# A change to a kernel

A Trainium2 kernel in Tile for eight cores. Each change is traced through the code before it is run; then its result is given, and at the end why.

## The inputs

From the reference program:

~~~python
D_MODEL = 1024
BATCH = 1
SEQ = 1024
DEPTH = 1
DEC_BATCH = 1
DEC_SEQ = 512
PAST_LEN = 128
MIX_WIDTH = D_MODEL
MLA_HEADS = 8
QK_NOPE = 64
QK_ROPE = 32
V_HEAD = 64
MLA_WIDTH = MLA_HEADS * V_HEAD
Q_LORA = 256
KV_LORA = 256
FNET_GROUPS = 4
FNET_WIDTH = MIX_WIDTH - MLA_WIDTH
FNET_GROUP_DIM = FNET_WIDTH // FNET_GROUPS
IN_COLS = Q_LORA + KV_LORA + QK_ROPE + FNET_WIDTH
D_FF = 2816
CONV_W = 3
ROPE_THETA = 10000.0
RMS_EPS = 1e-6
Q_BLOCK = 128
ATTN_SCALE = 1.0 / math.sqrt(QK_NOPE + QK_ROPE)
kernel_name = "hybrid_mla_fnet_convffn_encoder"
_drawn_inputs = setup_float32
def setup_float32(seed: int = 0) -> dict:
    key = jax.random.key(0)
    ks = jax.random.split(key, 20)
    f32 = jnp.float32
    def nrm(k, shape, fan_in):
        return jax.random.normal(k, shape, f32) * (fan_in ** -0.5)
    def gain(k, dim):
        return 1.0 + 0.02 * jax.random.normal(k, (DEPTH, dim), f32)
    return {
        "x_prompt": jax.random.normal(ks[0], (BATCH, SEQ, D_MODEL), f32),
        "x_sample": jax.random.normal(ks[1], (DEC_BATCH, DEC_SEQ, D_MODEL), f32),
        "g_pre_mix": gain(ks[2], D_MODEL),
        "w_in": nrm(ks[3], (DEPTH, D_MODEL, IN_COLS), D_MODEL),
        "g_q": gain(ks[4], Q_LORA),
        "w_uq": nrm(ks[5], (DEPTH, Q_LORA, MLA_HEADS * (QK_NOPE + QK_ROPE)), Q_LORA),
        "g_kv": gain(ks[6], KV_LORA),
        "w_ukv": nrm(ks[7], (DEPTH, KV_LORA, MLA_HEADS * (QK_NOPE + V_HEAD)), KV_LORA),
        "w_fnet": nrm(ks[8], (DEPTH, FNET_GROUPS, FNET_GROUP_DIM, FNET_GROUP_DIM), FNET_GROUP_DIM),
        "w_out": nrm(ks[9], (DEPTH, MIX_WIDTH, D_MODEL), MIX_WIDTH),
        "g_post_mix": gain(ks[10], D_MODEL),
        "g_pre_ffn": gain(ks[11], D_MODEL),
        "w_gate": nrm(ks[12], (DEPTH, D_MODEL, D_FF), D_MODEL),
        "w_up": nrm(ks[13], (DEPTH, D_MODEL, D_FF), D_MODEL),
        "conv_w": nrm(ks[14], (DEPTH, CONV_W, D_FF), CONV_W),
        "conv_b": 0.01 * jax.random.normal(ks[15], (DEPTH, D_FF), f32),
        "w_down": nrm(ks[16], (DEPTH, D_FF, D_MODEL), D_FF),
        "g_post_ffn": gain(ks[17], D_MODEL),
    }
def setup_float32(seed=0):
    import zlib
    import numpy as np
    out = dict(_drawn_inputs(seed))
    spreads = {}
    factors = {'g_pre_mix': 3.33,
     'g_q': 8.0,
     'g_kv': 8.0,
     'g_post_mix': 3.536,
     'g_pre_ffn': 3.388,
     'conv_b': 22.834,
     'g_post_ffn': 17.762}
    for name, (base, spread) in spreads.items():
        noise = np.random.default_rng([zlib.crc32(name.encode()), seed]).standard_normal(out[name].shape)
        drawn = base * np.exp(spread * noise) if base else spread * noise
        out[name] = __import__('jax').numpy.asarray(drawn.astype(out[name].dtype))
    for name, factor in factors.items():
        out[name] = (out[name] * factor).astype(out[name].dtype)
    return out
def setup_inputs():
    return {k: jnp.asarray(v).astype(jnp.bfloat16) for k, v in setup_float32(0).items()}
~~~

## The kernel

This version passes the check below.

~~~python
import math
import ml_dtypes
import numpy as np
import concourse.bass as bass
from concourse import mybir
from concourse.libnrt import PhysicalAddress, get_dma_mask_from_physical, logical_to_physical_core_id
BF = mybir.dt.bfloat16
FH = mybir.dt.float16
F32 = mybir.dt.float32
ALU = mybir.AluOpType
AF = mybir.ActivationFunctionType
AX = mybir.AxisListType
ALL = ("core_a", "core_b", "hbm")
GROUPS = [list(range(8))]
EPS = 1e-6
NF = 22
MSCALE = 256.0
def input_shard_spec():
    return {
        "x_prompt": (None, ALL, None),
        "x_sample": (None, ALL, None),
        "w_uq": (None, None, ALL),
        "w_ukv": (None, None, ALL),
    }
def _tables():
    l = np.arange(128)
    a = 2 * np.pi * (np.outer(l, l) % 128) / 128
    sc = 1 / math.sqrt(128)
    ident = np.eye(128)
    cst = np.concatenate([ident, np.cos(a) * sc, -np.sin(a) * sc], 1).astype(np.float16)
    tp = np.zeros((8, 128, 8, 256), np.float16)
    ts = np.zeros((8, 128, 8, 128), np.float16)
    for r in range(8):
        k = np.arange(r * 128, r * 128 + 128)
        s = np.arange(1024).reshape(8, 128)
        a = 2 * np.pi * ((s[:, :, None] * k) % 1024) / 1024
        tp[r, :, :, :128] = (np.cos(a) / 32).transpose(1, 0, 2)
        tp[r, :, :, 128:] = (np.sin(a) / 32).transpose(1, 0, 2)
        k = np.arange(r * 64, r * 64 + 64)
        s = np.arange(512).reshape(8, 64)
        a = 2 * np.pi * ((s[:, :, None] * k) % 512) / 512
        for h in range(2):
            ts[r, h * 64 : h * 64 + 64, :, :64] = (np.cos(a) / math.sqrt(512)).transpose(1, 0, 2)
            ts[r, h * 64 : h * 64 + 64, :, 64:] = (np.sin(a) / math.sqrt(512)).transpose(1, 0, 2)
    tp = tp.reshape(8 * 128, 2048)
    ts = ts.reshape(8 * 128, 1024)
    pos = np.arange(1024, dtype=np.float32)
    inv = 10000.0 ** (-np.arange(0, 32, 2, dtype=np.float32) / 32)
    ang = (pos[:, None] * inv[None, :]).astype(np.float32).T
    c, s = np.cos(ang), np.sin(ang)
    rope = np.concatenate([c, c, -s, s], 0).astype(np.float16)
    rope_all = rope
    rope = np.concatenate([np.concatenate([rope[:, r * 128 : r * 128 + 128], rope[:, r * 64 : r * 64 + 64]], 1) for r in range(8)], 0)
    j = np.arange(128)
    pair = (j[:, None] % 64 == j[None, :] % 64).astype(np.float32)
    return cst, tp, ts, rope, pair, rope_all
def kernel(tc, ins, outs):
    nc = tc.nc
    cst, tp, ts, rope, pair, rope_all = _tables()
    d_cst = nc.inline_tensor(cst, "t_cst")
    d_tp = nc.inline_tensor(tp, "t_tp")
    d_ts = nc.inline_tensor(ts, "t_ts")
    d_rope = nc.inline_tensor(rope, "t_rope")
    d_rall = nc.inline_tensor(rope_all, "t_rall")
    d_pair = nc.inline_tensor(pair, "t_pair")
    pid = nc.partition_id()
    V, S, G, T, Y = nc.vector, nc.scalar, nc.gpsimd, nc.tensor, nc.sync
    x_p, x_s = ins["x_prompt"][0], ins["x_sample"][0]
    w_in, w_out = ins["w_in"][0], ins["w_out"][0]
    SYNC = mybir.DependencyInfo(mybir.DependencyClass.Sync, mybir.DependencyReason.DATA)
    def after(a, b):
        tc.add_manual_dep(a.ins, b.ins.name, SYNC, reason="gate")
    PEE, ACE, DVE, PLE = mybir.EngineType.PE, mybir.EngineType.Activation, mybir.EngineType.DVE, mybir.EngineType.Pool
    with (
        tc.sbuf_pool(name="keep", bufs=1) as keep,
        tc.psum_pool(name="ps", bufs=1) as pp,
    ):
        def b1(name):
            return pp.tile([128, 512], F32, name=name, tag="b1", bufs=3)
        def b2(name):
            return pp.tile([128, 1024], F32, name=name, tag="b2", bufs=2)
        def bo(name):
            return pp.tile([128, 512], F32, name=name, tag="po", bufs=1)
        xr = keep.tile([128, 3, 512], BF, name="xr")
        gT = keep.tile([128, 108], F32, name="gT")
        gpm2 = keep.tile([128, 512], BF, name="gpm2")
        gpf2 = keep.tile([128, 512], BF, name="gpf2")
        cs = keep.tile([128, 384], FH, name="cs")
        pr = keep.tile([128, 128], F32, name="pr")
        eps = keep.tile([128, 1], F32, name="eps")
        ident = cs[:, 0:128]
        T9 = keep.tile([128, 9, 192], FH, name="T9")
        fT = keep.tile([128, 4, 192], FH, name="fT")
        x1 = keep.tile([128, 3, 512], F32, name="x1")
        h2 = keep.tile([128, 8, 196], FH, name="h2")
        hsend = keep.tile([128, 32], FH, name="hsend")
        hall = keep.tile([128, 10, 32], FH, name="hall")
        act = keep.tile([128, NF, 194], BF, name="act")
        wo = keep.tile([128, 8, 1024], BF, name="wo")
        wup = keep.tile([128, 8, 2816], BF, name="wup")
        scr = keep.tile([128, 1024], BF, name="scr")
        st = keep.tile([128, 32], F32, name="st")
        wz = keep.tile([128, 512], BF, name="wz")
        def rstd(dst, ssq, n, p=128):
            S.activation(dst, ssq, AF.Ln, scale=1.0 / n, bias=eps[0:p, :])
            S.activation(dst, dst, AF.Exp, scale=-0.5)
        def warm(n, bank=bo):
            d = bank("warm")
            for _ in range(n):
                T.matmul(d[:, 0:512], wz[:, 0:128], wz[:], start=True, stop=True)
        with tc.sbuf_pool(name="early", bufs=1) as ea:
            xp = ea.tile([128, 1024], BF, name="xp")
            xs = ea.tile([64, 1024], BF, name="xs")
            win = ea.tile([128, 8, 1056], BF, name="win")
            gr = ea.tile([108, 128], BF, name="gr")
            wkr = ea.tile([128, 8, 64], BF, name="wkr")
            hT = ea.tile([128, 8, 192], FH, name="hT")
            lat = ea.tile([128, 4, 192], FH, name="lat")
            lqa = ea.tile([128, 8, 384], FH, name="lqa")
            lkv = ea.tile([128, 8, 384], FH, name="lkv")
            krs = ea.tile([128, 192], FH, name="krs")
            kall = ea.tile([128, 8, 192], FH, name="kall")
            qall = ea.tile([128, 8, 128], FH, name="qall")
            rpg = ea.tile([128, 1024], FH, name="rpg")
            ub = ea.tile([128, 768], FH, name="ub")
            uall = ea.tile([128, 8, 768], FH, name="uall")
            tpt = ea.tile([128, 8, 256], FH, name="tpt")
            tst = ea.tile([128, 8, 128], FH, name="tst")
            rpo = ea.tile([128, 192], FH, name="rpo")
            wq = ea.tile([128, 2, 128], BF, name="wq")
            wkv = ea.tile([128, 2, 128], BF, name="wkv")
            wf = ea.tile([128, 4, 128], BF, name="wf")
            M12 = ea.tile([128, 2, 512], FH, name="M12")
            qs = ea.tile([128, 512], FH, name="qs")
            ks = ea.tile([128, 512], FH, name="ks")
            va = ea.tile([128, 12, 65], FH, name="va")
            ones = ea.tile([128, 128], BF, name="ones")
            asrc = ea.tile([64, 8, 192], FH, name="asrc")
            GH = [ea.tile([128, 512], FH, name=f"GH{i}") for i in range(3)]
            sq = scr[:, 0:768].rearrange("p (a t) -> p a t", a=4)
            rsb = ea.tile([128, 2, 192], F32, name="rsb")
            xnp = ea.tile([128, 1024], FH, name="xnp")
            xns = ea.tile([64, 1024], FH, name="xns")
            idb = ea.tile([128, 128], BF, name="idb")
            gatet = ea.tile([128, 8], FH, name="gatet")
            rtk = ea.tile([128, 2, 192], FH, name="rtk")
            mx = ea.tile([128, 12], F32, name="mx")
            mh = ea.tile([128, 12], FH, name="mh")
            rc = ea.tile([128, 12], F32, name="rc")
            w3 = w_in.rearrange("(k p) n -> p k n", p=128)
            Y.dma_start(out=xp[:], in_=x_p)
            Y.dma_start(out=xs[:], in_=x_s)
            off = 0
            offs = {}
            Y.dma_start(out=cs[:], in_=d_cst[:, :])
            for n, cnt in (("g_pre_mix", 8), ("g_q", 2), ("g_kv", 2), ("g_pre_ffn", 8), ("conv_b", 22)):
                (Y if n == "g_pre_mix" else G).dma_start(out=gr[off : off + cnt, :], in_=ins[n][0].rearrange("(r c) -> r c", c=128))
                offs[n] = off
                off += cnt
            G.dma_start(out=gr[off : off + 66, :], in_=ins["conv_w"][0].rearrange("j (r c) -> (j r) c", c=128))
            offs["conv_w"] = off
            Y.dma_start(out=win[:, :, 256:544], in_=w3[:, :, 256:544])
            Y.dma_start(out=win[:, :, 0:256], in_=w3[:, :, 0:256])
            Y.dma_start(out=wkv[:], in_=ins["w_ukv"][0].rearrange("(c p) n -> p c n", p=128))
            Y.dma_start(out=wq[:, :, 0:96], in_=ins["w_uq"][0].rearrange("(c p) n -> p c n", p=128))
            Y.dma_start(out=rpo[64:128, :], in_=d_rope[bass.ds(pid * 64, 64), :])
            Y.dma_start(out=win[:, :, 544:1056], in_=w3[:, :, 544:1056])
            Y.dma_start(out=rpg[64:128, :], in_=d_rall[:, :])
            Y.dma_start(out=wf[:], in_=ins["w_fnet"][0].rearrange("g l d -> l g d"))
            with tc.manual_schedule(engines={PEE, ACE, DVE}):
                S.preload_act_table_set("natural_log_exp_and_others")
                V.memset(wz[:], 0.0)
                V.memset(eps[:], EPS)
                V.memset(ones[:], 1.0 / 256)
                G.memset(kall[96:128, :, :], MSCALE)
                G.memset(ks[96:128, :], MSCALE)
                G.memset(va[:, :, 64:65], 1.0)
                G.memset(act[:, :, 128:130], 0.0)
                G.memset(hall[:], 0.0)
                warm(10)
                S.activation(scr[:], xp[:], AF.Square, accum_out=st[:, 0:1])
                rstd(st[:, 0:1], st[:, 0:1], 1024)
                V.scalar_tensor_tensor(xns[:], xs[:], 1.0, xs[:], ALU.mult, ALU.mult, accum_out=st[0:64, 1:2])
                rstd(st[0:64, 1:2], st[0:64, 1:2], 1024, 64)
                V.tensor_copy(idb[:], ident)
                gps = b1("gps")
                gpsb = gps[:].bitcast(BF)
                V.tensor_scalar(xnp[:], xp[:], st[:, 0:1], None, ALU.mult)
                V.tensor_scalar(xns[:], xs[:], st[0:64, 1:2], None, ALU.mult)
                T.transpose(gpsb[:, 0:8], gr[0:8, :], idb[0:8, 0:8])
                V.tensor_copy(gT[:, 0:8], gpsb[:, 0:8])
                for xn, P, c0 in ((xnp, 128, 0), (xns, 64, 128)):
                    tps = b1("tps")
                    tv = tps[:].bitcast(FH).rearrange("p (k t) -> p k t", k=8)[:, :, 0:P]
                    for k in range(8):
                        T.transpose(tv[:, k, :], xn[:, k * 128 : (k + 1) * 128], cs[0:P, 0:P])
                    if P == 128:
                        V.tensor_tensor(hT[:, :, 0:128], tv, gT[:, 0:8].unsqueeze(2).to_broadcast([128, 8, 128]), ALU.mult)
                    else:
                        for k in range(4):
                            S.activation(hT[:, k, 128:192], tv[:, k, :], AF.Copy, scale=gT[:, k : k + 1])
                        V.tensor_tensor(hT[:, 4:8, 128:192], tv[:, 4:8, :], gT[:, 4:8].unsqueeze(2).to_broadcast([128, 4, 64]), ALU.mult)
                warm(4)
                G.tensor_copy(wkr[:, :, 0:32], win[:, :, 512:544])
                G.tensor_copy(wkr[:, :, 32:48], win[:, :, 528:544])
                G.tensor_copy(wkr[:, :, 48:64], win[:, :, 512:528])
                G.tensor_copy(wq[:, :, 96:112], wq[:, :, 80:96])
                G.tensor_copy(wq[:, :, 112:128], wq[:, :, 64:80])
                lps = {}
                def lat_mm(w, i):
                    if i == 0:
                        lps[w] = b1("pl")
                    for k in range(8):
                        T.matmul(lps[w][:, i * 192 : i * 192 + 192], win[:, k, (2 * w + i) * 128 : (2 * w + i) * 128 + 128],
                                 hT[:, k, :], start=k == 0, stop=k == 7)
                    if i == 1:
                        S.activation(sq[:, 2 * w : 2 * w + 2, :], lps[w][:, 0:384].rearrange("p (i t) -> p i t", i=2), AF.Square)
                def lat_norm(w):
                    ms = bo("ms")
                    for i in range(2):
                        T.matmul(ms[:, 0:192], ones[:], sq[:, 2 * w + i, :], start=i == 0, stop=i == 1)
                    rstd(rsb[:, w, :], ms[:, 0:192], 1)
                    for i in range(2):
                        V.scalar_tensor_tensor(lat[:, 2 * w + i, :], lps[w][:, i * 192 : i * 192 + 192],
                                               gT[:, 8 + 2 * w + i : 9 + 2 * w + i], rsb[:, w, :], ALU.mult, ALU.mult)
                gps1 = b1("gps1")
                gps1b = gps1[:].bitcast(BF)
                T.transpose(gps1b[:, 0:12], gr[0:12, :], idb[0:12, 0:12])
                V.tensor_copy(gT[:, 8:12], gps1b[:, 8:12])
            pTs, atk = {}, {}
            lkvv = lkv[:].rearrange("p r (c t) -> p r c t", c=2)
            lqav = lqa[:].rearrange("p r (c t) -> p r c t", c=2)
            def krope():
                pk = b1("pkr")
                for k in range(8):
                    T.matmul(pk[64:128, 0:192], wkr[:, k, :], hT[:, k, :], start=k == 0, stop=k == 7)
                V.tensor_tensor(rtk[64:128, 0, :], pk[64:128, 0:192], rpo[64:128, :], ALU.mult)
                V.tensor_tensor(krs[64:96, :], rtk[64:96, 0, :], rtk[96:128, 0, :], ALU.add)
            pus_ = {}
            def u_mm(k0, k1):
                if k0 == 0:
                    pus_["p"] = b2("pu")
                for k in range(k0, k1):
                    T.matmul(pus_["p"][:, 0:512], hT[:, k, 0:128], win[:, k, 544:1056], start=k == 0, stop=k == 7)
                if k1 == 8:
                    S.activation(ub[:, 0:512], pus_["p"][:, 0:512], AF.Copy)
            def us_mm():
                pus = b2("pus")
                for k in range(8):
                    for h in range(2):
                        T.matmul(pus[h * 64 : h * 64 + 64, 0:256], hT[:, k, 128:192],
                                 win[:, k, 544 + h * 256 : 800 + h * 256], start=k == 0, stop=k == 7)
                S.activation(ub[:, 512:768], pus[:, 0:256], AF.Copy)
            def gains():
                gps2 = b1("gps2")
                gps2b = gps2[:].bitcast(BF)
                T.transpose(gps2b[:, 0:108], gr[:], idb[0:108, 0:108])
                V.tensor_copy(gT[:, 12:108], gps2b[:, 12:108])
            def k_mm():
                pk = [b1("pkk"), b1("pkk")]
                for c in range(2):
                    for h in range(2):
                        T.matmul(pk[h][h * 64 : h * 64 + 64, :].rearrange("p (r t) -> p r t", r=4), wkv[:, c, 0:64],
                                 lkvv[:, h * 4 : h * 4 + 4, c, 0:128], start=c == 0, stop=c == 1)
                S.activation(kall[0:64, 0:4, 0:128], pk[0][0:64, :].rearrange("p (r t) -> p r t", r=4), AF.Copy)
                V.tensor_copy(kall[0:64, 4:8, 0:128], pk[1][64:128, :].rearrange("p (r t) -> p r t", r=4))
            def ks_mm():
                pk = b1("pks")
                for c in range(2):
                    T.matmul(pk[0:64, :].rearrange("p (r t) -> p r t", r=8), wkv[:, c, 0:64], lkvv[:, :, c, 128:192], start=c == 0, stop=c == 1)
                S.activation(ks[0:64, :], pk[0:64, :], AF.Copy)
            def v_mm():
                pvv = b2("pv")
                for r in range(8):
                    for c in range(2):
                        T.matmul(pvv[:, r * 64 : r * 64 + 64], lkvv[:, r, c, 0:128], wkv[:, c, 64:128], start=c == 0, stop=c == 1)
                S.activation(va[:, 0:8, 0:64], pvv[:, 0:512].rearrange("p (r d) -> p r d", r=8), AF.Copy)
            def vs_mm():
                pvv = b2("pvs")
                for r in range(8):
                    h = r % 2
                    for c in range(2):
                        T.matmul(pvv[h * 64 : h * 64 + 64, r // 2 * 64 : r // 2 * 64 + 64], lkvv[:, r, c, 128:192], wkv[:, c, 64:128],
                                 start=c == 0, stop=c == 1)
                S.activation(va[:, 8:12, 0:64], pvv[:, 0:256].rearrange("p (r d) -> p r d", r=4), AF.Copy)
            def q_mm(i):
                pn, pq = b1("pqn"), (bo if i == 1 else b1)("pqr")
                t = 8 if i == 2 else 4
                dst = qs if i == 2 else qall[:, 4 * i : 4 * i + 4, :].rearrange("p r t -> p (r t)")
                pos = slice(512 * (i % 2), 512 * (i % 2) + 512)
                for c in range(2):
                    rhs = lqav[:, :, c, 128:192] if i == 2 else lqav[:, 4 * i : 4 * i + 4, c, 0:128]
                    T.matmul(pq[64:128, :].rearrange("p (r t) -> p r t", r=t), wq[:, c, 64:128], rhs, start=c == 0, stop=c == 1)
                    T.matmul(pn[0:64, :].rearrange("p (r t) -> p r t", r=t), wq[:, c, 0:64], rhs, start=c == 0, stop=c == 1)
                rtq = ea.tile([128, 512], FH, name="rtq", bufs=3)
                if i == 0:
                    V.tensor_tensor(rtq[64:128, :], pq[64:128, :], rpg[64:128, pos], ALU.mult)
                    S.activation(dst[0:64, :], pn[0:64, :], AF.Copy)
                else:
                    qraw = ea.tile([128, 512], F32, name="qraw", bufs=2)
                    S.activation(qraw[64:128, :], pq[64:128, :], AF.Copy)
                    G.tensor_tensor(rtq[64:128, :], qraw[64:128, :], rpg[64:128, pos], ALU.mult)
                    S.activation(dst[0:64, :], pn[0:64, :], AF.Copy)
                qadd[i] = (dst[64:96, :], rtq)
            qadd = {}
            def q_add(i):
                dst, rtq = qadd[i]
                V.tensor_tensor(dst, rtq[64:96, :], rtq[96:128, :], ALU.add)
            def pass1(j):
                s1 = b2("s1")
                for h in range(2):
                    T.matmul(s1[:, h * 512 : h * 512 + 512].rearrange("p (r t) -> p r t", r=4), qall[0:96, j, :],
                             kall[0:96, h * 4 : h * 4 + 4, 0:128], start=True, stop=True)
                V.reduce_max(mx[:, j : j + 1], s1[:], AX.X)
            def pass1s(i):
                s1 = b2("s1s")
                for h in range(2):
                    T.matmul(s1[:, h * 512 : h * 512 + 512], qs[0:96, (2 * i + h) * 128 : (2 * i + h) * 128 + 128], ks[0:96, :], start=True, stop=True)
                V.reduce_max(mx[:, 8 + 2 * i : 10 + 2 * i], s1[:].rearrange("p (h k) -> p h k", h=2), AX.X)
            def m12():
                for i in range(2):
                    pm = b1("pm12")
                    T.matmul(pm[:], cs[:, 128 + i * 128 : 256 + i * 128], wf[:].rearrange("l g d -> l (g d)"), start=True, stop=True)
                    S.activation(M12[:, i, :], pm[:], AF.Copy)
            qn = lambda ch: 2 if ch < 4 else 4
            def mhs(ch):
                j = ch * 2
                V.tensor_scalar(mh[:, j : j + qn(ch)], mx[:, j : j + qn(ch)], -1.0 / MSCALE, None, ALU.mult)
            def maxrow(ch):
                pr96 = bo("pr96")
                for qt in range(qn(ch)):
                    T.matmul(pr96[96:97, qt * 128 : qt * 128 + 128], mh[:, ch * 2 + qt : ch * 2 + qt + 1], ident, start=True, stop=True, tile_position=(0, 96))
                if ch < 4:
                    S.activation(qall[96:97, 2 * ch : 2 * ch + 2, :], pr96[96:97, 0:256].rearrange("p (r t) -> p r t", r=2), AF.Copy)
                else:
                    S.activation(qs[96:97, :], pr96[96:97, :], AF.Copy)
            s2s = {}
            def pass2s_mm(i):
                s2s[i] = b2("s2s")
                for j in range(2):
                    kt = 2 * i + j
                    T.matmul(s2s[i][:, j * 512 : j * 512 + 512], ks[0:97, kt * 128 : kt * 128 + 128], qs[0:97, :], start=True, stop=True)
            def pass2s_exp(i):
                if i == 0:
                    pTs[4] = ea.tile([128, 4, 512], FH, name="pT", tag="pT", bufs=3)
                S.activation(pTs[4][:, 2 * i : 2 * i + 2, :].rearrange("p k q -> p (k q)"), s2s[i][:], AF.Exp, scale=1.0 / math.sqrt(96.0))
            def pass2(ch, i):
                if i == 0:
                    pTs[ch] = ea.tile([128, 8, 256], FH, name="pT", tag="pT", bufs=3)
                s2 = b1("s2")
                for j in range(2):
                    T.matmul(s2[:, j * 256 : j * 256 + 256].rearrange("p (r t) -> p r t", r=2), kall[0:97, 2 * i + j, 0:128],
                             qall[0:97, 2 * ch : 2 * ch + 2, :], start=True, stop=True)
                S.activation(pTs[ch][:, 2 * i : 2 * i + 2, :].rearrange("p k q -> p (k q)"), s2[:], AF.Exp, scale=1.0 / math.sqrt(96.0))
            def pv(ch):
                kn = 8 if ch < 4 else 4
                n = qn(ch)
                po = bo("po")
                for qt in range(n):
                    for kt in range(kn):
                        T.matmul(po[:, qt * 65 : qt * 65 + 65], pTs[ch][:, kt, qt * 128 : qt * 128 + 128],
                                 va[:, (8 if ch == 4 else 0) + kt, :], start=kt == 0, stop=kt == kn - 1)
                pov = po[:, 0 : n * 65].rearrange("p (q d) -> p q d", d=65)
                rcv = rc[:, ch * 2 : ch * 2 + n].unsqueeze(2)
                V.reciprocal(rcv, pov[:, :, 64:65])
                atk[ch] = ea.tile([128, n, 64], FH, name="atk", tag=f"atk{n}", bufs=6 - n)
                V.tensor_tensor(atk[ch][:], pov[:, :, 0:64], rcv.to_broadcast([128, n, 64]), ALU.mult)
            def tr(c0, c1):
                pt = bo("pt")
                tiles = [(ch, qt) for ch in range(c0, c1) for qt in range(qn(ch))]
                ptv = pt[0:64, 0 : len(tiles) * 64].bitcast(FH)
                for i, (ch, qt) in enumerate(tiles):
                    T.transpose(ptv[:, i * 128 : i * 128 + 128], atk[ch][:, qt, :], ident)
                if c0 == 2:
                    S.activation(asrc[:, 2 * c0 : 2 * c1, 0:128], ptv.rearrange("p (r t) -> p r t", t=128), AF.Copy)
                elif c0 < 4:
                    V.tensor_copy(asrc[:, 2 * c0 : 2 * c1, 0:128], ptv.rearrange("p (r t) -> p r t", t=128))
                else:
                    V.tensor_copy(asrc[:, :, 128:192], ptv.rearrange("p (r t) -> p r t", r=8))
            pgs = {}
            def fa(part, g0, g1):
                if g0 == 0:
                    pgs[part] = b1("pg")
                for g in range(g0, g1):
                    for r in range(8):
                        T.matmul(pgs[part][:, g * 128 : g * 128 + 128].rearrange("p (a t) -> p a t", a=2), uall[:, r, g * 128 : g * 128 + 128],
                                 tpt[:, r, :].rearrange("p (a t) -> p a t", a=2)[:, :, part * 64 : part * 64 + 64], start=r == 0, stop=r == 7)
            def fa_out(part):
                S.activation(GH[part][:], pgs[part][:, 0:512], AF.Copy)
            def fas(g):
                if g == 0:
                    pgs["s"] = b2("pgs")
                pg = pgs["s"]
                for r in range(8):
                    for h in range(2):
                        T.matmul(pg[:, h * 512 + g * 128 : h * 512 + g * 128 + 128], uall[h * 64 : h * 64 + 64, r, 512 + g * 128 : 640 + g * 128],
                                 tst[h * 64 : h * 64 + 64, r, :], start=r == 0, stop=r == 7)
            def fas_out():
                S.activation(GH[2][:].rearrange("p (h n) -> p h n", h=2), pgs["s"][:].rearrange("p (h n) -> p h n", h=2)[:, :, 0:256], AF.Copy)
            def fb(part):
                pf = (bo if part == 2 else b1)("pf")
                for g in range(4):
                    for i in range(2):
                        T.matmul(pf[:, g * 64 : g * 64 + 64], M12[:, i, g * 128 : g * 128 + 128], GH[part][:, g * 128 + i * 64 : g * 128 + i * 64 + 64],
                                 start=i == 0, stop=i == 1)
                V.tensor_copy(fT[:, :, part * 64 : part * 64 + 64], pf[:, 0:256].rearrange("p (g t) -> p g t", g=4))
            def a2a(c, d):
                with tc.collective(replica_groups=GROUPS, shared_outs=[T9[0:64, 1:9, c:d], T9[64:128, 0:8, c:d]], sems=1) as cc:
                    (rv,) = cc.sems
                    i1 = cc.remote_dma_broadcast_einops(T9[0:64, 1:9, c:d], asrc[:, :, c:d], remote_sem=rv, rearrange="R p S f -> S p R f")
                    i2 = cc.remote_dma_broadcast_einops(T9[64:128, 0:8, c:d], asrc[:, :, c:d], remote_sem=rv, rearrange="R p S f -> S p R f")
                    cc.wait_inc(rv, i1 + i2, acquire=[T9[:, :, c:d]])
            lh = lambda k, a, b: T9[:, 2 * k + 1, a:b] if k < 4 else fT[:, k - 4, a:b]
            A0 = (0, 64, 130)
            H0 = (1, 65, 131)
            gpre = gT[:, 12:20]
            def sq_sum(src, c):
                S.activation(scr[:, 0:512], src, AF.Square, accum_out=st[:, c : c + 1])
            def pair_sum(c, p2):
                T.matmul(p2, pr[:], st[:, c : c + 1], start=True, stop=True)
            pms, sbs, hns, tms = {}, {}, {}, {}
            def mix(g, k0, k1):
                if k0 == 0:
                    pms[g] = b1("pm")
                for k in range(k0, k1):
                    for h in range(2):
                        T.matmul(pms[g][h * 64 : h * 64 + 64, :], lh(k, g * 64, g * 64 + 64), wo[:, k, h * 512 : h * 512 + 512],
                                 start=k == 0, stop=k == 7)
            def sA(g):
                sq_sum(pms[g][:], 2 + 4 * g)
            def pA(g):
                sbs["a", g] = bo("sba")[:, 0:1]
                pair_sum(2 + 4 * g, sbs["a", g])
            def rA(g):
                rstd(st[:, 3 + 4 * g : 4 + 4 * g], sbs["a", g], 1024)
            def tA(g):
                tms[g] = ea.tile([128, 512], F32, name="tmp", bufs=2)
                V.tensor_tensor(tms[g][:], pms[g][:], gpm2[:], ALU.mult)
            def resid(g):
                V.scalar_tensor_tensor(x1[:, g, :], tms[g][:], st[:, 3 + 4 * g : 4 + 4 * g], xr[:, g, :], ALU.mult, ALU.add)
            def sB(g):
                sq_sum(x1[:, g, :], 4 + 4 * g)
            def pB(g):
                sbs["b", g] = bo("sbb")[:, 0:1]
                pair_sum(4 + 4 * g, sbs["b", g])
            def rB(g):
                rstd(st[:, 5 + 4 * g : 6 + 4 * g], sbs["b", g], 1024)
            def hnorm(g):
                hns[g] = ea.tile([128, 512], FH, name="hn", bufs=2)
                V.tensor_scalar(hns[g][:], x1[:, g, :], st[:, 5 + 4 * g : 6 + 4 * g], None, ALU.mult)
            def trans(g):
                if g == 0:
                    sbs["t"] = b2("sbt")
                tv = sbs["t"][:].bitcast(FH)[:, g * 512 : g * 512 + 512].rearrange("p (j h t) -> p j h t", j=4, h=2)
                for j in range(4):
                    T.transpose(tv[:, j].rearrange("p h t -> p (h t)"), hns[g][:, j * 128 : j * 128 + 128], ident)
                V.tensor_tensor(h2[:, :, H0[g] : H0[g] + 64].rearrange("p (h j) t -> p j h t", h=2), tv,
                                gpre.rearrange("p (h j) -> p j h", h=2).unsqueeze(3).to_broadcast([128, 4, 2, 64]), ALU.mult)
            pus2, pue = {}, {}
            def up(g, f0, f1):
                for f in range(f0, f1):
                    if f % 8 == 0:
                        pus2[g] = b1("pu2")
                    for k in range(8):
                        T.matmul(pus2[g][:, (f % 8) * 64 : (f % 8) * 64 + 64], wup[:, k, f * 128 : f * 128 + 128], h2[:, k, H0[g] : H0[g] + 64],
                                 start=k == 0, stop=k == 7)
                    pue[g, f // 8] = pus2[g]
            def upo(g, i):
                n = min(8, NF - 8 * i)
                S.activation(act[:, 8 * i : 8 * i + n, A0[g] : A0[g] + 64], pue[g, i][:, 0 : n * 64].rearrange("p (f t) -> p f t", t=64), AF.Copy)
            with tc.manual_schedule(engines={PEE, ACE, DVE, PLE}):
                with tc.collective(replica_groups=GROUPS, shared_outs=[lkv[:], kall[64:96, :, :], lqa[:], uall[:]], sems=4) as cc:
                    s_kv, s_kr, s_q, s_u = cc.sems
                    ag = "R p f -> S p R f"
                    lat_mm(1, 0)
                    lat_mm(1, 1)
                    lat_mm(0, 0)
                    lat_norm(1)
                    i_kv = cc.remote_dma_broadcast_einops(lkv[:], lat[:, 2:4, :].rearrange("p c t -> p (c t)"), remote_sem=s_kv, repeat=ag)
                    lat_mm(0, 1)
                    krope()
                    i_kr = cc.remote_dma_broadcast_einops(kall[64:96, :, :], krs[64:96, :], remote_sem=s_kr, repeat=ag)
                    lat_norm(0)
                    i_q = cc.remote_dma_broadcast_einops(lqa[:], lat[:, 0:2, :].rearrange("p c t -> p (c t)"), remote_sem=s_q, repeat=ag)
                    u_mm(0, 8)
                    us_mm()
                    i_u = cc.remote_dma_broadcast_einops(uall[:], ub[:], remote_sem=s_u, repeat=ag)
                    cc.wait_inc(s_kv, i_kv, acquire=[lkv[:]])
                    cc.wait_inc(s_kr, i_kr, acquire=[kall[64:96, :, :]])
                    G.tensor_copy(ks[64:96, :].rearrange("p (r t) -> p r t", r=8), kall[64:96, :, 128:192])
                    gains()
                    m12()
                    k_mm()
                    ks_mm()
                    v_mm()
                    vs_mm()
                    cc.wait_inc(s_q, i_q, acquire=[lqa[:]])
                    q_mm(0)
                    q_add(0)
                    q_mm(1)
                    q_mm(2)
                    warm(1, b2)
                    cc.wait_inc(s_u, i_u, acquire=[uall[:]])
                gate1 = G.tensor_copy(gatet[:, 0:1], uall[:, 7, 0:1])
                wup3 = ins["w_up"][0].rearrange("(k p) n -> p k n", p=128)
                after(Y.dma_start(out=tpt[:].rearrange("p r k -> p (r k)"), in_=d_tp[bass.ds(pid * 128, 128), :]), gate1)
                after(Y.dma_start(out=tst[:].rearrange("p r k -> p (r k)"), in_=d_ts[bass.ds(pid * 128, 128), :]), gate1)
                after(Y.dma_start(out=wo[:], in_=w_out.rearrange("(k p) n -> p k n", p=128)), gate1)
                gm = ins["g_post_mix"]
                gf = ins["g_post_ffn"]
                after(Y.dma_start(out=pr[:], in_=d_pair[:, :]), gate1)
                for h in range(2):
                    after(Y.dma_start(out=xr[h * 64 : h * 64 + 64, 0:2, :], in_=x_p[:, h * 512 : h * 512 + 512].rearrange("(g t) n -> t g n", t=64)), gate1)
                    after(Y.dma_start(out=xr[h * 64 : h * 64 + 64, 2, :], in_=x_s[:, h * 512 : h * 512 + 512]), gate1)
                    after(Y.dma_start(out=gpm2[h * 64 : h * 64 + 64, :], in_=gm[0:1, h * 512 : h * 512 + 512].to_broadcast([64, 512])), gate1)
                for c in range(2):
                    after(Y.dma_start(out=wup[:, :, c * 256 : c * 256 + 256], in_=wup3[:, :, c * 256 : c * 256 + 256]), gate1)
                pass1(0)
                pass1(1)
                mhs(0)
                q_add(1)
                warm(2)
                pass1(2)
                warm(2)
                maxrow(0)
                pass1(3)
                mhs(1)
                pass2(0, 0)
                pass2(0, 1)
                pass1(4)
                pass2(0, 2)
                pass2(0, 3)
                maxrow(1)
                pass1(5)
                mhs(2)
                pass2(1, 0)
                pass2(1, 1)
                pv(0)
                pass1(6)
                maxrow(2)
                pass2(1, 2)
                pass2(1, 3)
                pass1(7)
                mhs(3)
                pass2(2, 0)
                pass2(2, 1)
                pv(1)
                pass2(2, 2)
                pass2(2, 3)
                maxrow(3)
                q_add(2)
                pass1s(0)
                pass2(3, 0)
                pass2(3, 1)
                pv(2)
                pass2(3, 2)
                pass2(3, 3)
                tr(0, 2)
                fa(0, 0, 1)
                pv(3)
                pass1s(1)
                mhs(4)
                tr(2, 4)
                a2a(0, 128)
                gate2 = G.tensor_copy(gatet[:, 1:2], T9[:, 4, 0:1])
                wups = []
                def load_up(a, b, gate):
                    for c in range(a, b):
                        wups.append(Y.dma_start(out=wup[:, :, c * 256 : c * 256 + 256], in_=wup3[:, :, c * 256 : c * 256 + 256]))
                        after(wups[-1], wups[-4] if c > a + 2 else gate)
                load_up(2, 5, gate2)
                fa(0, 1, 3)
                maxrow(4)
                fa(0, 3, 4)
                fa_out(0)
                pass2s_mm(0)
                pass2s_exp(0)
                mix(0, 0, 4)
                fb(0)
                pass2s_mm(1)
                pass2s_exp(1)
                mix(0, 4, 8)
                sA(0)
                tA(0)
                fa(1, 0, 1)
                pv(4)
                pA(0)
                rA(0)
                fa(1, 1, 3)
                tr(4, 5)
                a2a(128, 192)
                gate3 = G.tensor_copy(gatet[:, 2:3], T9[:, 4, 128:129])
                load_up(5, 11, gate3)
                for h in range(2):
                    after(Y.dma_start(out=gpf2[h * 64 : h * 64 + 64, :], in_=gf[0:1, h * 512 : h * 512 + 512].to_broadcast([64, 512])), wups[-2])
                resid(0)
                fa(1, 3, 4)
                sB(0)
                fa_out(1)
                mix(1, 0, 4)
                pB(0)
                rB(0)
                fb(1)
                fas(0)
                mix(1, 4, 8)
                hnorm(0)
                sA(1)
                fas(1)
                fas_out()
                trans(0)
                tA(1)
                pA(1)
                rA(1)
                resid(1)
                mix(2, 0, 4)
                fb(2)
                up(0, 0, 2)
                sB(1)
                mix(2, 4, 8)
                pB(1)
                rB(1)
                sA(2)
                hnorm(1)
                up(0, 2, 6)
                tA(2)
                pA(2)
                rA(2)
                resid(2)
                up(0, 6, 8)
                upo(0, 0)
                trans(1)
                up(0, 8, 13)
                sB(2)
                pB(2)
                rB(2)
                hnorm(2)
                up(0, 13, 16)
                upo(0, 1)
                up(0, 16, NF)
                upo(0, 2)
                S.preload_act_table_set("gelu_apprx_tanh_and_others")
                trans(2)
                for g in (1, 2):
                    for i in range(3):
                        up(g, 8 * i, min(NF, 8 * i + 8))
                        upo(g, i)
        with tc.sbuf_pool(name="late", bufs=1, reuse_waits="tile") as la:
            wga = la.tile([128, 8, 2816], BF, name="wga")
            wga3 = ins["w_gate"][0].rearrange("(k p) n -> p k n", p=128)
            for c in range(11):
                wups.append(Y.dma_start(out=wga[:, :, c * 256 : c * 256 + 256], in_=wga3[:, :, c * 256 : c * 256 + 256]))
                after(wups[-1], wups[-4])
            wd = la.tile([128, NF, 1024], BF, name="wd")
            wd3 = ins["w_down"][0].rearrange("(f p) n -> p f n", p=128)
            for f in range(0, NF, 2):
                wups.append(Y.dma_start(out=wd[:, f : f + 2, :], in_=wd3[:, f : f + 2, :]))
                after(wups[-1], wups[-4])
            hs = hsend[:].rearrange("p (k e) -> p k e", e=4)
            for e, c in enumerate((1, 128, 131, 194)):
                G.tensor_copy(hs[:, :, e : e + 1], h2[:, :, c : c + 1])
            with tc.collective(replica_groups=GROUPS, shared_outs=[hall[:, 1:9, :]], sems=1) as cc:
                (rv,) = cc.sems
                inc = cc.remote_dma_broadcast_einops(hall[:, 1:9, :], hsend[:], remote_sem=rv, repeat="R p f -> S p R f")
                cc.wait_inc(rv, inc, acquire=[hall[:]])
            hv = hall[:].rearrange("p r (k e) -> p r k e", e=4)
            for c, d, e in ((0, 0, 1), (129, 2, 0), (130, 0, 3), (195, 2, 2)):
                V.tensor_copy(h2[:, :, c : c + 1], hv[:, bass.ds(pid + d, 1), :, e : e + 1].rearrange("p r k e -> p (r k) e"))
            cw = lambda j, f: gT[:, offs["conv_w"] + j * 22 + f : offs["conv_w"] + j * 22 + f + 1]
            cb = lambda f: gT[:, offs["conv_b"] + f : offs["conv_b"] + f + 1]
            o0 = outs[0][0].rearrange("(r g t) n -> g t r n", g=2, t=64)
            o1 = outs[1][0].rearrange("(r t) n -> t r n", t=64)
            cvs, ges = {}, {}
            def gate_a(f):
                pg2 = (bo if f % 4 == 3 else b1)("pg2")
                for k in range(8):
                    T.matmul(pg2[:, 0:196], wga[:, k, f * 128 : f * 128 + 128], h2[:, k, :], start=k == 0, stop=k == 7)
                cv = cvs[f] = la.tile([128, 194], F32, name="cv", bufs=3)
                S.activation(cv[:], pg2[:, 1:195], AF.Identity, scale=cw(1, f), bias=cb(f))
                V.scalar_tensor_tensor(cv[:], pg2[:, 0:194], cw(0, f), cv[:], ALU.mult, ALU.add)
                V.scalar_tensor_tensor(cv[:], pg2[:, 2:196], cw(2, f), cv[:], ALU.mult, ALU.add)
            def gate_b(f):
                ge = la.tile([128, 194], BF, name="ge", bufs=3)
                S.activation(ge[:], cvs[f][:], AF.Gelu_apprx_tanh)
                G.tensor_tensor(act[:, f, :], ge[:], act[:, f, :], ALU.mult)
            with tc.manual_schedule(engines={PEE, ACE, DVE}):
                for f in range(NF):
                    gate_a(f)
                    if f:
                        gate_b(f - 1)
                gate_b(NF - 1)
                S.preload_act_table_set("natural_log_exp_and_others")
                pds = {}
                def down(g, f0, f1):
                    if f0 == 0:
                        pds[g] = b2("pd")
                    for f in range(f0, f1):
                        for h in range(2):
                            T.matmul(pds[g][h * 64 : h * 64 + 64, 0:512], act[:, f, A0[g] : A0[g] + 64], wd[:, f, h * 512 : h * 512 + 512],
                                     start=f == 0, stop=f == NF - 1)
                def finish(g):
                    pd = pds[g]
                    tmp = la.tile([128, 512], F32, name="tmp", bufs=2)
                    yb = la.tile([128, 2, 256], BF, name="yb", bufs=3)
                    c = 14 + 2 * g
                    p2 = bo("p2")
                    sq_sum(pd[:, 0:512], c)
                    pair_sum(c, p2[:, 0:1])
                    rstd(st[:, c + 1 : c + 2], p2[:, 0:1], 1024)
                    ya = wup[:].rearrange("p k n -> p (k n)")[:, g * 4096 : g * 4096 + 4096].rearrange("p (c r n) -> p c r n", r=8, c=2)
                    V.tensor_tensor(tmp[:], pd[:, 0:512], gpf2[:], ALU.mult)
                    for i in range(2):
                        n = slice(i * 256, i * 256 + 256)
                        V.scalar_tensor_tensor(yb[:, i, :], tmp[:, n], st[:, c + 1 : c + 2], x1[:, g, n], ALU.mult, ALU.add)
                    with tc.collective(replica_groups=GROUPS, shared_outs=[ya], sems=2, stream=f"y{g}") as cc:
                        for arm in tc.SwitchCoreId([mybir.EngineType.Pool]):
                            rank = arm.logical % 8
                            base = arm.logical - rank
                            phys = [logical_to_physical_core_id(base + q, arm.node_id_4, trn_type="TRN2") for q in range(8)]
                            to = PhysicalAddress.from_phys(phys[0], node_id=arm.node_id_4)
                            masks = [get_dma_mask_from_physical(q, phys[0]) for q in phys]
                            for i in range(2):
                                cc.remote_dma(ya[:, i, rank, :], yb[:, i, :], remote_sem=cc.sems[i], pid=to.pnc, routing_id=to.rid, dma_engine_mask=masks[rank])
                            if rank == 0:
                                for i in range(2):
                                    cc.wait_inc(cc.sems[i], sum(bin(m).count("1") for m in masks), acquire=[ya[:, i]])
                    for i in range(2):
                        for h in range(2):
                            a0 = h * 512 + i * 256
                            Y.dma_start(out=(o0[g] if g < 2 else o1)[:, :, a0 : a0 + 256], in_=ya[h * 64 : h * 64 + 64, i])
                down(0, 0, NF)
                down(1, 0, 4)
                finish(0)
                down(1, 4, NF)
                down(2, 0, 4)
                finish(1)
                down(2, 4, NF)
                finish(2)
~~~

## The check

Each version is built for the chip and then run in the instruction-level simulator with its race detector on. The run must end, and the outputs must be finite and agree with the reference within bounds. A version can fail by a data race, a semaphore race, a deadlock, NaN or inf, wrong values, a read of memory that it has not written, or a refusal by the build. The simulator fills memory that was never written with NaN and refuses most reads of bytes that still belong to an earlier tile. Tile gives a tile its slot at its first write; tiles of one tag take their slots in the order in which the code first writes them, while other ready work may be reordered; a deadlock over slots is found when the kernel is built.

## Change 1, to the kernel above

~~~diff
--- before.py
+++ after.py
@@ -145,7 +145,7 @@
             gatet = ea.tile([128, 8], FH, name="gatet")
             rtk = ea.tile([128, 2, 192], FH, name="rtk")
             mx = ea.tile([128, 12], F32, name="mx")
-            mh = ea.tile([128, 12], FH, name="mh")
+            mh = ea.tile([128, 4, 128], FH, name="mh")
             rc = ea.tile([128, 12], F32, name="rc")
             w3 = w_in.rearrange("(k p) n -> p k n", p=128)
             Y.dma_start(out=xp[:], in_=x_p)
@@ -175,6 +175,7 @@
                 G.memset(kall[96:128, :, :], MSCALE)
                 G.memset(ks[96:128, :], MSCALE)
                 G.memset(va[:, :, 64:65], 1.0)
+                G.memset(mh[:], 0.0)
                 G.memset(act[:, :, 128:130], 0.0)
                 G.memset(hall[:], 0.0)
                 warm(10)
@@ -325,11 +326,11 @@
             qn = lambda ch: 2 if ch < 4 else 4
             def mhs(ch):
                 j = ch * 2
-                V.tensor_scalar(mh[:, j : j + qn(ch)], mx[:, j : j + qn(ch)], -1.0 / MSCALE, None, ALU.mult)
+                V.tensor_scalar(mh[:, ch % 2 * 2 : ch % 2 * 2 + qn(ch), 96:97], mx[:, j : j + qn(ch)].unsqueeze(2), -1.0 / MSCALE, None, ALU.mult)
             def maxrow(ch):
                 pr96 = bo("pr96")
                 for qt in range(qn(ch)):
-                    T.matmul(pr96[96:97, qt * 128 : qt * 128 + 128], mh[:, ch * 2 + qt : ch * 2 + qt + 1], ident, start=True, stop=True, tile_position=(0, 96))
+                    T.matmul(pr96[:, qt * 128 : qt * 128 + 128], mh[:, ch % 2 * 2 + qt, :], ident, start=True, stop=True)
                 if ch < 4:
                     S.activation(qall[96:97, 2 * ch : 2 * ch + 2, :], pr96[96:97, 0:256].rearrange("p (r t) -> p r t", r=2), AF.Copy)
                 else:
@@ -367,16 +368,22 @@
                 V.tensor_tensor(atk[ch][:], pov[:, :, 0:64], rcv.to_broadcast([128, n, 64]), ALU.mult)
             def tr(c0, c1):
                 pt = bo("pt")
-                tiles = [(ch, qt) for ch in range(c0, c1) for qt in range(qn(ch))]
-                ptv = pt[0:64, 0 : len(tiles) * 64].bitcast(FH)
+                tiles = [(ch, qt) for ch in range(c0, c1) for qt in range(0, qn(ch), 2)]
+                n = len(tiles)
+                ptv = pt[:, 0 : n * 64].bitcast(FH)
                 for i, (ch, qt) in enumerate(tiles):
-                    T.transpose(ptv[:, i * 128 : i * 128 + 128], atk[ch][:, qt, :], ident)
-                if c0 == 2:
-                    S.activation(asrc[:, 2 * c0 : 2 * c1, 0:128], ptv.rearrange("p (r t) -> p r t", t=128), AF.Copy)
-                elif c0 < 4:
-                    V.tensor_copy(asrc[:, 2 * c0 : 2 * c1, 0:128], ptv.rearrange("p (r t) -> p r t", t=128))
-                else:
-                    V.tensor_copy(asrc[:, :, 128:192], ptv.rearrange("p (r t) -> p r t", r=8))
+                    T.transpose(ptv[:, i * 128 : i * 128 + 128], atk[ch][:, qt : qt + 2, :].rearrange("p q d -> p (q d)"), ident)
+                for h in range(2):
+                    rows = ptv[h * 64 : h * 64 + 64, :]
+                    if c0 < 4:
+                        dst, rows = asrc[:, 2 * c0 + h : 2 * c1 : 2, 0:128], rows.rearrange("p (r t) -> p r t", t=128)
+                    else:
+                        dst = asrc[:, :, 128:192].rearrange("p (i h r) t -> p i h r t", h=2, r=2)[:, :, h]
+                        rows = rows.rearrange("p (i r t) -> p i r t", i=2, r=2)
+                    if c0 == 2:
+                        S.activation(dst, rows, AF.Copy)
+                    else:
+                        V.tensor_copy(dst, rows)
             pgs = {}
             def fa(part, g0, g1):
                 if g0 == 0:
@@ -547,6 +554,7 @@
                 pv(1)
                 pass2(2, 2)
                 pass2(2, 3)
+                fa(0, 0, 1)
                 maxrow(3)
                 q_add(2)
                 pass1s(0)
@@ -556,7 +564,7 @@
                 pass2(3, 2)
                 pass2(3, 3)
                 tr(0, 2)
-                fa(0, 0, 1)
+                fa(0, 1, 2)
                 pv(3)
                 pass1s(1)
                 mhs(4)
@@ -569,59 +577,56 @@
                         wups.append(Y.dma_start(out=wup[:, :, c * 256 : c * 256 + 256], in_=wup3[:, :, c * 256 : c * 256 + 256]))
                         after(wups[-1], wups[-4] if c > a + 2 else gate)
                 load_up(2, 5, gate2)
-                fa(0, 1, 3)
+                fa(0, 2, 3)
                 maxrow(4)
                 fa(0, 3, 4)
                 fa_out(0)
                 pass2s_mm(0)
                 pass2s_exp(0)
-                mix(0, 0, 4)
+                fa(1, 0, 1)
                 fb(0)
                 pass2s_mm(1)
                 pass2s_exp(1)
-                mix(0, 4, 8)
+                mix(0, 0, 8)
                 sA(0)
                 tA(0)
-                fa(1, 0, 1)
-                pv(4)
+                fa(1, 1, 3)
                 pA(0)
                 rA(0)
-                fa(1, 1, 3)
+                resid(0)
+                pv(4)
+                fa(1, 3, 4)
+                fa_out(1)
+                sB(0)
+                fas(0)
+                fas(1)
                 tr(4, 5)
                 a2a(128, 192)
                 gate3 = G.tensor_copy(gatet[:, 2:3], T9[:, 4, 128:129])
                 load_up(5, 11, gate3)
                 for h in range(2):
                     after(Y.dma_start(out=gpf2[h * 64 : h * 64 + 64, :], in_=gf[0:1, h * 512 : h * 512 + 512].to_broadcast([64, 512])), wups[-2])
-                resid(0)
-                fa(1, 3, 4)
-                sB(0)
-                fa_out(1)
-                mix(1, 0, 4)
+                fas_out()
+                fb(1)
                 pB(0)
                 rB(0)
-                fb(1)
-                fas(0)
-                mix(1, 4, 8)
                 hnorm(0)
+                mix(1, 0, 8)
                 sA(1)
-                fas(1)
-                fas_out()
+                tA(1)
                 trans(0)
-                tA(1)
+                fb(2)
+                up(0, 0, 3)
                 pA(1)
                 rA(1)
                 resid(1)
-                mix(2, 0, 4)
-                fb(2)
-                up(0, 0, 2)
+                mix(2, 0, 8)
                 sB(1)
-                mix(2, 4, 8)
                 pB(1)
                 rB(1)
                 sA(2)
                 hnorm(1)
-                up(0, 2, 6)
+                up(0, 3, 6)
                 tA(2)
                 pA(2)
                 rA(2)
~~~

### Trace

1. Hunks in order.
 - `mh` grows from `[128, 12]` to `[128, 4, 128]` FH, 24 to 1024 bytes per partition.
 - `G.memset(mh[:], 0.0)` is added in the first manual block.
 - `mhs` writes column 96 of slots `ch % 2 * 2` onward.
 - `maxrow` uses a full 128-column stationary operand and writes all partitions of `pr96` (tag `po`).
 - `tr` transposes two query tiles at once into 128 PSUM partitions and evacuates in two halves to `asrc`.
 - `fa(0, 0, 1)` moves ahead of `maxrow(3)`, and `fa(0, 1, 2)` takes its old place.
 - The tail is reordered: `fa`, `fb`, `fas`, `mix`, `pv(4)`, `tr(4, 5)`, `resid`, `up`. This touches tags `b1`, `b2`, `po`.

2. Does the larger `mh` fit?
 - `keep`: wup 45056, wo 16384, act 8536, x1 6144, T9 3456, h2 3136, xr 3072, scr 2048, fT 1536, the rest about 5650; near 95016 in all.
 - `early`, unrotated: win 16896, uall 12288, lqa and lkv 12288, tpt 4096, xp and xs 4096, xnp and xns 4096, the others; near 87970 with the old `mh`.
 - `early`, rotated: rtq 3072, qraw 4096, pT 12288, atk 2048, tmp 4096, hn 2048; that is 27648.
 - The old total is about 210630. Adding 1000, and about 80 for rounding to 32 bytes, gives about 211710.
 - The Trainium skill's SBUF page gives about 208 KiB usable, 212992 bytes. About 1.2 KiB is left, so it fits, narrowly.
 - The `late` pool needs about 100.8 KB after `early` is closed and does not set the peak.

3. Is `mh` written before it is read, and are slots kept until read?
 - The memset covers every column, so the unused columns of the stationary operand are zero rather than NaN.
 - The memset on Pool and `mhs` on DVE overlap in `mh`, and Tile tracks that write after write.
 - Slots: ch 0 uses 0,1; ch 1 uses 2,3; ch 2 uses 0,1; ch 3 uses 2,3; ch 4 uses 0 to 3.
 - The code order is mhs(0), maxrow(0), mhs(1), maxrow(1), mhs(2), maxrow(2), mhs(3), maxrow(3), mhs(4), maxrow(4). No slot is rewritten in program order before its reader, and the tracked read orders the rewrite.
 - The shapes are `[128, 2, 1]` on both sides, and `[128, 4, 1]` for ch 4.

4. Does `maxrow` still put the right numbers in row 96?
 - The product is `mh[:, slot, :].T @ ident`, so `pr96[96, n] = mh[n, slot, 96]`, the negated scaled maximum of query n.
 - Both operands are FH. The output is 128 columns of fp32, and four of them fill one 2 KiB bank.
 - Each matmul is a single start/stop. A later start clears bits of the bank and not data, by the skill's PSUM page, so the earlier columns survive.
 - Without `tile_position` the operands start at partition 0, the full array. The readers still take `pr96[96:97]`. Closed.

5. Does the paired transpose index heads and tokens correctly?
 - The input `atk[ch][:, qt : qt + 2, :]` flattens to `[128, 128]`, and the output partition is `h*64 + d`.
 - tr(0, 2): tiles (0,0) and (1,0), n = 2, `ptv` is `[128, 256]` FH. For h = 0, `asrc[:, 0:4:2]` is ranks 0, 2; for h = 1, `1:4:2` is 1, 3. The required rank is 2*ch + h. Agrees.
 - tr(2, 4): h = 0 gives 4, 6; h = 1 gives `5:8:2`, 5, 7. Agrees.
 - tr(4, 5): tiles (4,0) and (4,2). A token is r*64 + t and its rank is 2*qt + r = 4i + 2h + r. The rearrange `(i h r)` gives the same rank, and both sides are `[64, 2, 2, 64]`.
 - Every rank is written before `a2a` reads `asrc`.

6. Are the new evacuations legal?
 - The h = 1 source is PSUM partitions 64 to 127 and the destination is SBUF partitions 0 to 63. Two 64-partition operands with separate starts are the form of `kall[0:64, 4:8, 0:128]` from `pk[1][64:128]` on DVE.
 - For c0 = 2 it runs on ScalarE. The skill's SBUF page gives each operand its own start address and one channel count, which carries the same shift.
 - The FH transposes are contiguous runs of 128 from an aligned start, so every pair is a whole word. One bank is read by a single engine per call.

7. Does holding `pgs[0]` earlier starve tag `b1` (three slots)?
 - `fa(0, 0, 1)` takes one slot before pass2(3, 0), and it is held until `fa_out(0)`.
 - pass2(3, 0..3) needs one slot at a time, freed by its own exp; two remain. Would a fixed rotation block the third `s2`? Slots come from a free pool, so the held slot is skipped.
 - `fa_out(0)` frees it; then come pgs[1], pf of fb(0), and pms[0]: at most three live, with pf freed by its own copy.
 - tA(0) frees pms[0] and fa_out(1) frees pgs[1] before fb(1) and mix(1). tA(1) frees pms[1] before mix(2), while pus2[0] holds another slot. No shortage.

8. Tags `po` (one slot) and `b2` (two).
 - `po` in the new order: pr96(3), pv(2), pt, pv(3), pt, pr96(4), sba(0), pv(4), pt, sbb(0), pf(2), sba(1). Each reader is issued on its engine before the next one is needed: rA(0) precedes pv(4), and fb(2)'s copy precedes pA(1).
 - `b2`: s2s[0] and s2s[1] end at pass2s_exp(1); pgs["s"] runs from fas(0) to fas_out; sbt starts after that and stays until trans(2). No cycle.

9. Are inputs ready in the new tail?
 - The `fa` ranges for part 0 are 0-1, 1-2, 2-3, 3-4, all before fa_out(0). Part 1 has 0-1, 1-3, 3-4 before fa_out(1). The groups in one bank are closed one after another.
 - fb(0) precedes mix(0, 0, 8), fb(1) precedes mix(1, 0, 8), and fas_out precedes fb(2), which precedes mix(2, 0, 8). So `fT` is written before each k ≥ 4 read.
 - mix(0) and mix(1) read `T9` columns 0 to 127 after the first a2a; mix(2) reads 128 to 191 after the second.
 - sB(0) follows resid(0), pB(0) follows sB(0), hnorm(0) follows rB(0), and trans(0) precedes up(0, 0, 3). The ranges 0-3 and 3-6 leave no gap.

10. Cross-engine cycle check.
 - PE reaches tr(4, 5) after pv(4). DVE reaches pv(4)'s divide after resid(0), which needs rA(0) on ScalarE, which needs pA(0), earlier on PE.
 - ScalarE's fa_out(1) and sB(0) need only earlier PE and DVE work. Pool's second `a2a` needs tr(4, 5), and nothing ahead of tr(4, 5) needs it. No loop.

11. Weighing. No certain fault was met. The riskiest accesses are the half-swapped evacuations into `asrc`, closed by the rank arithmetic of step 5, and the SBUF total, closed by the limit of about 208 KiB of step 2. The expected result is a pass, the remaining doubt being the thin space margin and the strided slice.

Verdict before the run: it passes the check (chance of passing: 87 in 100).

### Result

The version passed the check.

## Why change 1 passed

A near version was refused by the build:

~~~text
ValueError: Not enough space for pool "early" with 115.9375 kb per partition, max_allocated=0 in MemoryType.SB. There was 115.03125 kb per partition left
Pool allocated at kernel.py:134
~~~

From that version to this one:

~~~diff
--- before.py
+++ after.py
@@ -146,5 +146,5 @@
             rtk = ea.tile([128, 2, 192], FH, name="rtk")
             mx = ea.tile([128, 12], F32, name="mx")
-            mh = ea.tile([128, 12, 128], FH, name="mh")
+            mh = ea.tile([128, 4, 128], FH, name="mh")
             rc = ea.tile([128, 12], F32, name="rc")
             w3 = w_in.rearrange("(k p) n -> p k n", p=128)
@@ -327,9 +327,9 @@
             def mhs(ch):
                 j = ch * 2
-                V.tensor_scalar(mh[:, j : j + qn(ch), 96:97], mx[:, j : j + qn(ch)].unsqueeze(2), -1.0 / MSCALE, None, ALU.mult)
+                V.tensor_scalar(mh[:, ch % 2 * 2 : ch % 2 * 2 + qn(ch), 96:97], mx[:, j : j + qn(ch)].unsqueeze(2), -1.0 / MSCALE, None, ALU.mult)
             def maxrow(ch):
                 pr96 = bo("pr96")
                 for qt in range(qn(ch)):
-                    T.matmul(pr96[:, qt * 128 : qt * 128 + 128], mh[:, ch * 2 + qt, :], ident, start=True, stop=True)
+                    T.matmul(pr96[:, qt * 128 : qt * 128 + 128], mh[:, ch % 2 * 2 + qt, :], ident, start=True, stop=True)
                 if ch < 4:
                     S.activation(qall[96:97, 2 * ch : 2 * ch + 2, :], pr96[96:97, 0:256].rearrange("p (r t) -> p r t", r=2), AF.Copy)
~~~

The place most likely to break was SBUF space. The tools' message decides it: pool "early" may not exceed what `keep` leaves, 115.03125 kb per partition.

The near version had `mh = ea.tile([128, 12, 128], FH, name="mh")`, 12 × 128 × 2 = 3072 bytes, and needed 115.9375 kb, 0.90625 kb (928 bytes) too much. `mh = ea.tile([128, 4, 128], FH, name="mh")` takes 1024 bytes, so the pool falls by 2048 bytes to 113.9375 kb. That leaves 1.09375 kb, 1120 bytes.

Four slots suffice only because `mhs` and `maxrow` both index with `ch % 2 * 2`. Chunks 0 and 2 share slots 0 and 1, chunks 1 and 3 share 2 and 3, and chunk 4 takes all four. The code issues `maxrow(0)` before `mhs(2)`, `maxrow(1)` before `mhs(3)`, and `maxrow(3)` before `mhs(4)`; Tile orders each overwrite after the tracked read.

`G.memset(mh[:], 0.0)` fills the unused columns, and only column 96 is rewritten, so the full-width matmul reads no NaN. In `tr`, the slices by `h` return each half to its own rank.

The trace in hindsight. The forecast was right, and step 2 decided it, with steps 3 and 5 closing the slot reuse and the rank mapping. One number in step 2 is off: "About 1.2 KiB is left". From the message, 115.03125 − 113.9375 = 1.09375 kb, 1120 bytes; the trace's 212992 − 211710 = 1282 bytes. The conclusion that it fits stands. The result settles the doubts of step 11, the thin margin and the strided slices, for the build and simulator. A run on a chip was not run. Step 7 rested on the slots coming from a free pool, which agrees with the pass.

To carry over. When a change widens a tile in a nearly full SBUF pool, total the pool in bytes against what the outer pool leaves. If slots are then shared, check that every chunk's last read is issued before its slot is rewritten.
